# A change to a kernel

A Trainium2 kernel in Tile for eight cores. Each change is traced through the code before it is run; then its result is given, and at the end why.

## The reference

~~~python
import math
import jax, jax.numpy as jnp
from jax import lax
import numpy as np
D_MODEL = 1024
BATCH = 1
SEQ = 1024
DEPTH = 1
CHUNK = 64
N_META = 16
N_HEADS = 8
HEAD_DIM = 64
V_HEAD_DIM = 2 * HEAD_DIM
ATT_QK = N_HEADS * 2 * HEAD_DIM
ATT_V = N_HEADS * V_HEAD_DIM
CONV_CH = D_MODEL
CONV_K = 31
D_FF = 2816
FFN_CONV_K = 3
QB = 128
NEG_INF = -1e30
IN_COLS = 2 * ATT_QK + ATT_V + 2 * CONV_CH + 2 * D_MODEL
kernel_name = "hybrid_diffattn_conformer_conv_stream_block"
def _rms(x, w, eps=1e-6):
    xf = x.astype(jnp.float32)
    y = xf * lax.rsqrt(jnp.mean(xf * xf, axis=-1, keepdims=True) + eps)
    return (y * w.astype(jnp.float32)).astype(x.dtype)
def _layernorm(x, w, b, eps=1e-5):
    xf = x.astype(jnp.float32)
    mu = jnp.mean(xf, axis=-1, keepdims=True)
    xc = xf - mu
    y = xc * lax.rsqrt(jnp.mean(xc * xc, axis=-1, keepdims=True) + eps)
    return (y * w.astype(jnp.float32) + b.astype(jnp.float32)).astype(x.dtype)
def _causal_dwconv(x, w, b):
    k, c = w.shape
    y = lax.conv_general_dilated(
        x, w[:, None, :].astype(x.dtype), window_strides=(1,), padding=[(k - 1, 0)],
        dimension_numbers=('NWC', 'WIO', 'NWC'), feature_group_count=c)
    return y + b.astype(x.dtype)
def _diff_attention(q, k, v, lam, cid):
    b, lp = q.shape[0], q.shape[1]
    nblk = lp // QB
    qf = q.astype(jnp.float32) * (HEAD_DIM ** -0.5)
    kf = k.astype(jnp.float32)
    vf = v.astype(jnp.float32)
    def block(i):
        start = i * QB
        qb = lax.dynamic_slice_in_dim(qf, start, QB, axis=1)
        qc = lax.dynamic_slice_in_dim(cid, start, QB, axis=0)
        s = jnp.einsum('bqhmd,bkhmd->bhmqk', qb, kf)
        mask = cid[None, :] <= qc[:, None]
        p = jax.nn.softmax(jnp.where(mask, s, NEG_INF), axis=-1)
        a = p[:, :, 0] - lam * p[:, :, 1]
        return jnp.einsum('bhqk,bkhe->bqhe', a, vf)
    o = lax.map(block, jnp.arange(nblk))
    return jnp.moveaxis(o, 0, 1).reshape(b, lp, N_HEADS, V_HEAD_DIM)
def setup_float32(seed: int = 0) -> dict:
    key = jax.random.key(0)
    ks = jax.random.split(key, 24)
    f32 = jnp.float32
    nrm = lambda k, shape, scale: (jax.random.normal(k, shape, f32) * scale)
    gain = lambda k, shape: 1.0 + 0.05 * jax.random.normal(k, shape, f32)
    L = DEPTH
    return {
        "x": nrm(ks[0], (BATCH, SEQ, D_MODEL), 1.0),
        "meta_tokens": nrm(ks[1], (N_META, D_MODEL), 0.5),
        "norm_mix_w": gain(ks[2], (L, D_MODEL)),
        "w_in": nrm(ks[3], (L, D_MODEL, IN_COLS), D_MODEL ** -0.5),
        "lambda_q1": nrm(ks[4], (L, HEAD_DIM), 0.1),
        "lambda_k1": nrm(ks[5], (L, HEAD_DIM), 0.1),
        "lambda_q2": nrm(ks[6], (L, HEAD_DIM), 0.1),
        "lambda_k2": nrm(ks[7], (L, HEAD_DIM), 0.1),
        "subln_w": gain(ks[8], (L, V_HEAD_DIM)),
        "conv_dw_w": nrm(ks[9], (L, CONV_K, CONV_CH), CONV_K ** -0.5),
        "conv_dw_b": nrm(ks[10], (L, CONV_CH), 0.02),
        "conv_ln_w": gain(ks[11], (L, CONV_CH)),
        "conv_ln_b": nrm(ks[12], (L, CONV_CH), 0.02),
        "w_conv_out": nrm(ks[13], (L, CONV_CH, D_MODEL), CONV_CH ** -0.5),
        "w_out": nrm(ks[14], (L, D_MODEL, D_MODEL), D_MODEL ** -0.5),
        "norm_ffn_w": gain(ks[15], (L, D_MODEL)),
        "w_up": nrm(ks[16], (L, D_MODEL, 2 * D_FF), D_MODEL ** -0.5),
        "ffn_dw_w": nrm(ks[17], (L, FFN_CONV_K, 2 * D_FF), FFN_CONV_K ** -0.5),
        "ffn_dw_b": nrm(ks[18], (L, 2 * D_FF), 0.02),
        "w_down": nrm(ks[19], (L, D_FF, D_MODEL), D_FF ** -0.5),
        "norm_final_w": gain(ks[20], (D_MODEL,)),
    }
def reference_float32(x, meta_tokens, norm_mix_w, w_in, lambda_q1, lambda_k1, lambda_q2, lambda_k2,
              subln_w, conv_dw_w, conv_dw_b, conv_ln_w, conv_ln_b, w_conv_out, w_out,
              norm_ffn_w, w_up, ffn_dw_w, ffn_dw_b, w_down, norm_final_w):
    b, s, d = x.shape
    total = s + N_META
    lp = ((total + QB - 1) // QB) * QB
    meta = jnp.broadcast_to(meta_tokens[None].astype(x.dtype), (b, N_META, d))
    h = jnp.concatenate([meta, x], axis=1)
    h = jnp.pad(h, ((0, 0), (0, lp - total), (0, 0)))
    pos = jnp.arange(lp)
    cid = jnp.where(pos < N_META, 0, (pos - N_META) // CHUNK + 1)
    splits = [ATT_QK, 2 * ATT_QK, 2 * ATT_QK + ATT_V,
              2 * ATT_QK + ATT_V + 2 * CONV_CH, 2 * ATT_QK + ATT_V + 2 * CONV_CH + D_MODEL]
    for l in range(DEPTH):
        lambda_init = 0.8 - 0.6 * math.exp(-0.3 * l)
        n = _rms(h, norm_mix_w[l])
        z = n @ w_in[l]
        q, k, v, glu, g_att, g_conv = jnp.split(z, splits, axis=-1)
        lam = (jnp.exp(jnp.sum(lambda_q1[l].astype(jnp.float32) * lambda_k1[l].astype(jnp.float32)))
               - jnp.exp(jnp.sum(lambda_q2[l].astype(jnp.float32) * lambda_k2[l].astype(jnp.float32)))
               + lambda_init)
        q = q.reshape(b, lp, N_HEADS, 2, HEAD_DIM)
        k = k.reshape(b, lp, N_HEADS, 2, HEAD_DIM)
        v = v.reshape(b, lp, N_HEADS, V_HEAD_DIM)
        o = _diff_attention(q, k, v, lam, cid)
        y_att = (_rms(o, subln_w[l]) * (1.0 - lambda_init)).reshape(b, lp, ATT_V).astype(h.dtype)
        u = glu[..., :CONV_CH] * jax.nn.sigmoid(glu[..., CONV_CH:])
        u = _causal_dwconv(u, conv_dw_w[l], conv_dw_b[l])
        u = jax.nn.silu(_layernorm(u, conv_ln_w[l], conv_ln_b[l]))
        y_conv = u @ w_conv_out[l]
        m = jax.nn.sigmoid(g_att) * y_att + jax.nn.sigmoid(g_conv) * y_conv
        h = h + m @ w_out[l]
        n2 = _rms(h, norm_ffn_w[l])
        up = _causal_dwconv(n2 @ w_up[l], ffn_dw_w[l], ffn_dw_b[l])
        gate, val = jnp.split(up, 2, axis=-1)
        h = h + (jax.nn.silu(gate) * val) @ w_down[l]
    out = _rms(h, norm_final_w)
    return out[:, N_META:N_META + s]
_drawn_inputs = setup_float32
def setup_float32(seed=0):
    import zlib
    import numpy as np
    out = dict(_drawn_inputs(seed))
    spreads = {}
    factors = {'lambda_k1': 4.194,
     'lambda_q2': 4.465,
     'conv_dw_b': 4.839,
     'conv_ln_w': 2.966,
     'conv_ln_b': 8.0,
     'ffn_dw_b': 4.263,
     'subln_w': 3.628,
     'norm_ffn_w': 2.941}
    for name, (base, spread) in spreads.items():
        noise = np.random.default_rng([zlib.crc32(name.encode()), seed]).standard_normal(out[name].shape)
        drawn = base * np.exp(spread * noise) if base else spread * noise
        out[name] = __import__('jax').numpy.asarray(drawn.astype(out[name].dtype))
    for name, factor in factors.items():
        out[name] = (out[name] * factor).astype(out[name].dtype)
    return out
def setup_inputs():
    return {k: jnp.asarray(v).astype(jnp.bfloat16) for k, v in setup_float32(0).items()}
def reference(**inputs):
    out = reference_float32(**{k: v.astype(jnp.float32) for k, v in inputs.items()})
    return jax.tree.map(lambda v: v.astype(jnp.bfloat16), out)
~~~

## The kernel

This version passes the check below. Parts that the changes do not touch are left out, as marked.

~~~python
import concourse.bass as bass
import concourse.tile as tile
from concourse import mybir
from concourse.masks import make_identity
BF = mybir.dt.bfloat16
F32 = mybir.dt.float32
ACT = mybir.ActivationFunctionType
ALU = mybir.AluOpType
AX = mybir.AxisListType
GROUPS = [list(range(8))]
NP = 1040
CHUNKS = [(0, 400), (400, 784), (784, 1040)]
SEC = {"q": 0, "k": 1, "v": 2, "ga": 3, "gb": 4, "gatt": 5, "gconv": 6}
# ... lines 14 to 19 left out
def kernel(tc, ins, outs):
    nc = tc.nc
    V, S, G, T, SY = nc.vector, nc.scalar, nc.gpsimd, nc.tensor, nc.sync
    x = ins["x"]
    out = outs[0]
    pid = SY.partition_id()
    from contextlib import ExitStack
    with ExitStack() as es:
        arena = es.enter_context(tc.tile_pool(name="arena", bufs=1))
        const = es.enter_context(tc.tile_pool(name="const", bufs=1))
        work = es.enter_context(tc.tile_pool(name="work", bufs=1))
        small = es.enter_context(tc.tile_pool(name="small", bufs=4))
        att_es = ExitStack()
        dram = es.enter_context(tc.tile_pool(name="dram", bufs=1, space=bass.MemoryType.DRAM))
        rot = att_es.enter_context(tc.tile_pool(name="rot", bufs=2))
        att = att_es.enter_context(tc.tile_pool(name="att", bufs=1))
# ... lines 36 to 44 stand in the diff
        w_o = arena.tile([128, 8, 1024], BF, name="w_o", offset=16384)
        nT = arena.tile([128, 8, NP], BF, name="nT", offset=90112)
        wi = {}
        for n, s in SEC.items():
            wi[n] = arena.tile([128, 8, 128], BF, name=f"wi_{n}", offset=106752 + 2048 * s)
        XOFF = 32768
        U4OFF = 121088
        ident = const.tile([128, 128], BF, name="ident")
        make_identity(nc, ident[:])
        ones_inv = const.tile([128, 128], BF, name="ones_inv")
        V.memset(ones_inv[:], 1.0 / 1024)
        identf = const.tile([128, 128], F32, name="identf")
        V.tensor_copy(identf[:], ident[:])
        onesf = const.tile([128, 128], F32, name="onesf")
# ... lines 59 to 64 stand in the diff
            n = o.shape[0]
# ... lines 66 to 72 stand in the diff
        V.memset(vec1[:], 0.0)
        V.memset(vec2[:], 0.0)
        def rows(name, n):
            a = ins[name]
            a = a[0] if len(a.shape) == 2 else a
            return a.rearrange("(r c) -> r c", c=128)
        for j in range(8):
            xt.append(arena.tile([128, 1024], BF, name=f"x{j}", offset=XOFF + 2048 * j))
            (S if j % 2 else SY).dma_start(xt[j][:], x[0, 128 * j:128 * (j + 1), :])
            if j == 1:
                S.dma_start(vec1[0:8, :], rows("norm_mix_w", 8))
        def load_wi(n):
            src = ins["w_in"][0].rearrange("(k p) c -> p k c", p=128)
            SY.dma_start(wi[n][:], src[:, :, bass.ds(pid * 128 + SEC[n] * 1024, 128)])
        for n in ["gb", "ga", "k", "q", "v", "gconv", "gatt"]:
            load_wi(n)
        cw = const.tile([8, 4, 128], BF, name="cw")
        V.memset(cw[:], 0.0)
        wsrc = ins["conv_dw_w"][0]
        SY.dma_start(cw[0:7], wsrc[0:28, :].rearrange("(s r) c -> s r c", r=4))
        SY.dma_start(cw[7:8, 0:3], wsrc[28:31, :].rearrange("(s r) c -> s r c", r=3))
        lam4 = const.tile([128, 4, 64], BF, name="lam4")
        for q, n in enumerate(["lambda_q1", "lambda_k1", "lambda_q2", "lambda_k2"]):
            SY.dma_start(lam4[:, q, :], ins[n][0:1, :].to_broadcast([128, 64]))
        SY.dma_start(vec1[8:16, :], rows("conv_ln_w", 8))
        SY.dma_start(vec1[16:24, :], rows("conv_ln_b", 8))
        SY.dma_start(vec1[24:32, :], rows("norm_ffn_w", 8))
        SY.dma_start(vec1[32:76, :], rows("ffn_dw_b", 44))
        SY.dma_start(vec1[76:77, :], ins["conv_dw_b"][:, :])
        SY.dma_start(vec1[77:78, :], ins["subln_w"][:, :])
# ... lines 103 to 176 stand in the diff
        T.transpose(pv2[:], vec2[:], ident[:])
        V.tensor_copy(VC2[:], pv2[:, 0:88])
        lnh = const.tile([128, 16], F32, name="lnh")
        V.tensor_single_scalar(lnh[:], VC1[:, 8:24], 0.5, ALU.mult)
        subw = const.tile([128, 1], F32, name="subw")
        V.tensor_single_scalar(subw[:], VC1[:, 77:78], 0.8, ALU.mult)
        wffn = VC1[:, 24:32]
        bff = VC1[:, 32:76]
        cb = VC1[:, 76:77]
        fw = [VC1[:, 80:124], VC2[:, 0:44], VC2[:, 44:88]]
        lp = const.tile([128, 2, 64], F32, name="lp")
        V.tensor_tensor(lp[:], lam4[:, 0::2, :], lam4[:, 1::2, :], ALU.mult)
        ls = const.tile([128, 2], F32, name="ls")
        V.tensor_reduce(ls[:], lp[:], AX.X, ALU.add)
        le = const.tile([128, 2], F32, name="le")
        S.activation(le[:], ls[:], ACT.Exp)
        nlam = const.tile([128, 1], F32, name="nlam")
        V.tensor_scalar(nlam[:], le[:, 1:2], le[:, 0:1], -0.2, ALU.subtract, ALU.add)
        cw4 = const.tile([128, 4, 8], F32, name="cw4")
        pc = psf([128, 4, 8], BF, "pc")
        cwg = const.tile([8, 4, 4, 32], BF, name="cwg")
        V.tensor_copy(cwg[:], cw[:].rearrange("s r (g c) -> s g r c", g=4))
        for g in range(4):
            T.transpose(pc[:, g, :], cwg[:, g].rearrange("s r c -> s (r c)"), ident[0:8, 0:8])
        V.tensor_single_scalar(cw4[:], pc[:], 0.5, ALU.mult)
        m32 = const.tile([128, 32], BF, name="m32")
        V.tensor_copy(m32[0:32], ident[0:32, 0:32])
        for r in range(1, 4):
            V.tensor_copy(m32[32 * r:32 * r + 32], ident[32 * r:32 * r + 32, 32 * r:32 * r + 32])
        WC = const.tile([128, 32, 32], BF, name="WC")
        G.tensor_tensor(WC[:], m32[:].unsqueeze(1).to_broadcast([128, 32, 32]),
                        cw4[:].rearrange("p g s -> p (g s)").unsqueeze(2).to_broadcast([128, 32, 32]), ALU.mult)
        def windows(dst, c):
            t0, t1 = CHUNKS[c]
            lo = max(t0, 16)
            s0 = (lo - 16) // 128
            n = (t1 - lo) // 128
# ... lines 214 to 326 stand in the diff
                for g in range(4):
                    T.matmul(p[32 * g:32 * g + 32, 0:n], WC[:, g * 8 + s, :], U4[:, g, t0 + 4 * s:t0 + 4 * s + n],
                             start=(s == 0), stop=(s == 7), tile_position=(0, 32 * g))
            dst, off = windows(S1[:, :, 0, :], c)
# ... lines 331 to 343 stand in the diff
            tc.add_manual_dep(d.ins, w_in_flight[-3 if len(w_in_flight) > 2 else 0].ins.name,
                              mybir.DependencyInfo(mybir.DependencyClass.Sync, mybir.DependencyReason.DATA),
                              reason="pace")
            w_in_flight.append(d)
        for w, n in ((w_co, "w_conv_out"), (w_o, "w_out")):
            src = ins[n][0].rearrange("(k p) c -> p k c", p=128)
            for k in range(0, 8, 2):
                load_w(w[:, k:k + 2, :], src[:, k:k + 2, :])
        wu_src = ins["w_up"][0].rearrange("(k p) c -> p k c", p=128)
        wu = {}
        for b in range(11):
            for h in range(2):
                idx = 2 * b + h
                off = 32768 + 4096 * idx if idx < 14 else 90112 + 4096 * (idx - 14)
                wu[b, h] = arena.tile([128, 8, 256], BF, name=f"wu{idx}", offset=off)
# ... lines 359 to 361 left out
        for b in range(11):
            load_wu(b)
        b8 = lambda a: a.unsqueeze(1).to_broadcast([128, 8, 130])
        def tstat(p, c, src):
            for o, lo in ((0, 2), (1, 0)):
                for k in range(8):
                    T.matmul(p[:, c + o:c + o + 1], src[:, k, lo:lo + 128], ones_inv[:, 0:1], start=(k == 0), stop=(k == 7))
        def spread(p, col):
            L = work.tile([128, 128], F32, name="L")
            V.tensor_scalar(L[:], onesf[:], col[:, 0:1], None, ALU.mult)
            L2 = work.tile([2, 128], F32, name="L2")
# ... lines 373 to 425 stand in the diff
                    x[0].rearrange("(s t) d -> s t d", t=128)[0:7, 126:128, :])
        xl = work.tile([128, 1024], BF, name="xl", tag="xl")
        xh = work.tile([2, 1024], BF, name="xh")
# ... lines 429 to 447 stand in the diff
        hsq = work.tile([128, 8, 130], BF, name="hsq", tag="usq")
        hw = work.tile([128, 8, 130], F32, name="hw", tag="R1")
        def post_o(j, n, p):
            V.scalar_tensor_tensor(h2[:, j:j + n, :], p, 0.5, xT[:, j:j + n, :], ALU.mult, ALU.add)
            S.activation(hsq[:, j:j + n, :], h2[:, j:j + n, :], ACT.Square)
            V.tensor_tensor(hw[:, j:j + n, :], h2[:, j:j + n, :], wffn[:, j:j + n].unsqueeze(2).to_broadcast([128, n, 130]),
                            ALU.mult)
        dmajor(w_o, mT, post_o)
        pms = psf([128, 2], F32, "pms")
        tstat(pms, 0, hsq)
        r2 = work.tile([128, 2], F32, name="r2")
        V.tensor_single_scalar(r2[:], pms[:], 1e-6, ALU.add)
        for a in range(2):
            G.tensor_tensor(r2[:, a:a + 1], r2[:, a:a + 1], mhalf[:], ALU.pow)
        pr2 = psf([128, 130], F32, "pr2")
        spread(pr2, r2)
        n2 = work.tile([128, 8, 130], BF, name="n2", tag="thz")
        for k in (0, 4):
            V.tensor_tensor(n2[:, k:k + 4, :], hw[:, k:k + 4, :], pr2[:].unsqueeze(1).to_broadcast([128, 4, 130]), ALU.mult)
        hb = work.tile([128, 8, 128], BF, name="hb", tag="m2")
        S.copy(hb[:], h2[:, :, 2:130])
        psum_es.close()
        att_es.close()
        rot = es.enter_context(tc.tile_pool(name="ffn", bufs=2, reuse_waits="tile"))
        wd_src = ins["w_down"][0].rearrange("(i p) c -> p i c", p=128)
        wd = []
        for b in range(11):
            off = 122880 + 4096 * b if b < 3 else 4096 * (b - 3)
            t = arena.tile([128, 2, 1024], BF, name=f"wd{b}", offset=off)
            wd.append(t)
            SY.dma_start(t[:], wd_src[:, 2 * b:2 * b + 2, :])
        wf = const.tile([128, 1024], BF, name="wf")
        SY.dma_start(wf[:], ins["norm_final_w"][:].unsqueeze(0).to_broadcast([128, 1024]))
        with tc.tile_pool(name="pa", bufs=1, space=bass.MemoryType.PSUM) as pa, \
                tc.tile_pool(name="pu", bufs=6, space=bass.MemoryType.PSUM) as pu:
            acc = pa.tile([128, 1024], F32, name="acc")
            for i in range(22):
# ... lines 485 to 487 left out
                for h in range(2):
                    for k in range(8):
                        T.matmul(p[:, h, :], wu[b, h][:, k, o:o + 128], n2[:, k, :], start=(k == 0), stop=(k == 7))
                for h in range(2):
                    ci = 22 * h + i
                    g0 = rot.tile([128, 128], F32, name=f"g0{h}")
                    S.activation(g0[:], p[:, h, 2:130], ACT.Identity, bias=bff[:, ci:ci + 1], scale=fw[2][:, ci:ci + 1])
                    g1 = rot.tile([128, 128], F32, name=f"g1{h}")
                    V.scalar_tensor_tensor(g1[:], p[:, h, 1:129], fw[1][:, ci:ci + 1], g0[:], ALU.mult, ALU.add)
                    g2 = rot.tile([128, 128], F32, name=f"g2{h}")
                    V.scalar_tensor_tensor(g2[:], p[:, h, 0:128], fw[0][:, ci:ci + 1], g1[:], ALU.mult, ALU.add)
                    res.append(g2)
                sg = rot.tile([128, 128], F32, name="sg")
                S.activation(sg[:], res[0][:], ACT.Silu)
                aT = rot.tile([128, 128], BF, name="aT")
                G.tensor_tensor(aT[:], sg[:], res[1][:], ALU.mult)
                for h in range(2):
                    T.matmul(acc[:, 512 * h:512 * h + 512], aT[:], wd[i // 2][:, i % 2, 512 * h:512 * h + 512],
                             start=(i == 0), stop=False, skip_group_check=True)
                if i == 1:
                    for j in range(8):
                        T.matmul(acc[:, 128 * j:128 * j + 128], hb[:, j, :], ident[:], start=False, stop=False,
                                 skip_group_check=True)
# ... lines 511 to 515 left out
            fin = work.tile([128, 1024], BF, name="fin", tag="xl")
            V.scalar_tensor_tensor(fin[:], acc[:], frs[:], wf[:], ALU.mult, ALU.mult)
        fall = arena.tile([128, 8, 1024], BF, name="fall", offset=90112)
        with tc.collective(replica_groups=GROUPS, shared_outs=[fall[:]], sems=1) as cc:
            inc = cc.remote_dma_broadcast_einops(fall[:], fin[:], remote_sem=cc.sems[0], repeat="R p f -> S p R f")
            cc.wait_inc(cc.sems[0], inc, acquire=[fall[:]])
# ... lines 522 to 524 left out
~~~

## The check

Each version is built for the chip and then run in the instruction-level simulator with its race detector on. The run must end, and the outputs must be finite and agree with the reference within bounds. A version can fail by a data race, a semaphore race, a deadlock, NaN or inf, wrong values, a read of memory that it has not written, or a refusal by the build. The simulator fills memory that was never written with NaN and refuses most reads of bytes that still belong to an earlier tile. Tile gives a tile its slot at its first write; tiles of one tag take their slots in the order in which the code first writes them, while other ready work may be reordered; a deadlock over slots is found when the kernel is built. The race detector takes semaphore waits and drains, with what follows from them, as order. Queue order serves between TensorE's matmuls and transposes, except in the row-tile case below; on another engine it does not order a compute instruction's write after an earlier compute instruction's read, whatever the distance. It also counts as data races, when nothing orders them, two engines on one PSUM bank and 32-partition quadrant, reads included; two matmuls from different row tiles of one tiling mode into one bank and quadrant; and two Pool instructions in which different Q7 cores both read or both write the same 16 partitions, the cores being counted from each operand's start partition. A wait on an engine's compute instruction covers its earlier compute instructions. Most reads of SBUF or PSUM bytes last written under another tensor's name are refused, padding included.

## Change 1, to the kernel above

~~~diff
--- before.py
+++ after.py
@@ -36,9 +36,12 @@
         psum_es = ExitStack()
         pb = psum_es.enter_context(tc.tile_pool(name="pb", bufs=2, space=bass.MemoryType.PSUM))
         pa_ = psum_es.enter_context(tc.tile_pool(name="pa_", bufs=2, space=bass.MemoryType.PSUM))
-        pf_ = psum_es.enter_context(tc.tile_pool(name="pf_", bufs=2, space=bass.MemoryType.PSUM))
+        po_ = psum_es.enter_context(tc.tile_pool(name="po_", bufs=1, space=bass.MemoryType.PSUM))
+        pf_ = psum_es.enter_context(tc.tile_pool(name="pf_", bufs=1, space=bass.MemoryType.PSUM))
         def psa(shape, dt, name):
             return pa_.tile(shape, dt, name=name, tag="a")
+        def pso(shape, dt, name):
+            return po_.tile(shape, dt, name=name, tag="o")
         def psf(shape, dt, name):
             return pf_.tile(shape, dt, name=name, tag="f")
         w_co = arena.tile([128, 8, 1024], BF, name="w_co", offset=0)
@@ -59,6 +62,8 @@
         V.memset(onesf[:], 1.0)
         eps6 = const.tile([128, 1], F32, name="eps6")
         V.memset(eps6[:], 1e-6)
+        warm = const.tile([128, 1], F32, name="warm")
+        S.activation(warm[:], eps6[:], ACT.Tanh)
         mhalf = const.tile([128, 1], F32, name="mhalf")
         V.memset(mhalf[:], -0.5)
         def rpow(o, i, eps):
@@ -66,7 +71,7 @@
             G.tensor_single_scalar(o, i, eps, ALU.add)
             G.tensor_tensor(o, o, mhalf[:n], ALU.pow)
         xt = []
-        xm = rot.tile([16, 1024], BF, name="xm", tag="xn")
+        xm = arena.tile([16, 1024], BF, name="xm", offset=49152)
         SY.dma_start(xm[:], ins["meta_tokens"][:, :])
         vec1 = const.tile([128, 128], BF, name="vec1")
         vec2 = const.tile([128, 128], BF, name="vec2")
@@ -103,74 +108,106 @@
         SY.dma_start(vec1[80:124, :], ins["ffn_dw_w"][0, 0].rearrange("(r c) -> r c", c=128))
         SY.dma_start(vec2[0:44, :], ins["ffn_dw_w"][0, 1].rearrange("(r c) -> r c", c=128))
         last_vec = SY.dma_start(vec2[44:88, :], ins["ffn_dw_w"][0, 2].rearrange("(r c) -> r c", c=128))
+        man = tc.manual_schedule(engines={mybir.EngineType.PE, mybir.EngineType.Activation, mybir.EngineType.DVE})
+        man.__enter__()
         VC1 = const.tile([128, 128], F32, name="VC1")
         VC2 = const.tile([128, 88], F32, name="VC2")
         wmix = const.tile([128, 8], F32, name="wmix")
-        def norm_T(xtile, n, p0):
+        upad = arena.tile([128, 1072], BF, name="upad", offset=129664)
+        S1 = work.tile([128, 8, 2, 130], BF, name="S1")
+        S2 = work.tile([128, 8, 130], BF, name="S2")
+        kT = att.tile([128, NP], BF, name="kT")
+        qT = att.tile([128, NP], BF, name="qT")
+        sa = att.tile([128, NP], BF, name="sa")
+        vx = att.tile([128, 9, 128], BF, name="vx")
+        V.memset(upad[:, 0:30], 0.0)
+        V.memset(upad[:, 1070:1072], 0.0)
+        def norm_A(xtile, n):
             sq = rot.tile([128, 1024], BF, name="sqj", tag="at")
             ss = small.tile([128, 1], F32, name="ss")
             S.activation(sq[:n], xtile[:n], ACT.Square, scale=1.0 / 32, accum_out=ss[:n])
             rs = small.tile([128, 1], F32, name="rs")
             rpow(rs[:n], ss[:n], 1e-6)
-            dg = small.tile([128, 128], BF, name="dg")
-            V.tensor_scalar(dg[:n, :n], ident[:n, :n], rs[:n], None, ALU.mult)
-            pt = pb.tile([128, 8, 128], F32, name="pt", tag="s")
+            return rs
+        def norm_B(xtile, n, p0, rs):
+            xn = rot.tile([128, 1024], BF, name="xn")
+            V.tensor_scalar(xn[:n], xtile[:n], rs[:n], None, ALU.mult)
+            pt = pb.tile([128, 8, 128], BF, name="pt", tag="s")
             for k in range(8):
-                T.matmul(pt[:, k, :n], xtile[:n, 128 * k:128 * (k + 1)], dg[:n, :n], start=True, stop=True)
-            V.tensor_tensor(nT[:, :, p0:p0 + n], pt[:, :, :n], wmix[:].unsqueeze(2).to_broadcast([128, 8, n]), ALU.mult)
-        pv = psa([128, 8], BF, "pv")
-        T.transpose(pv[:], vec1[0:8, :], ident[0:8, 0:8])
-        V.tensor_copy(wmix[:], pv[:])
-        upad = arena.tile([128, 1072], BF, name="upad", offset=129664)
-        V.memset(upad[:, 0:30], 0.0)
-        V.memset(upad[:, 1070:1072], 0.0)
+                T.transpose(pt[:, k, :n], xn[:n, 128 * k:128 * (k + 1)], ident[:n, :n])
+            V.tensor_copy(nT[:, :, p0:p0 + n], pt[:, :, :n])
+        def scale_wi(n):
+            if n == "gb":
+                for k in range(8):
+                    S.mul(wi[n][:, k, :], wi[n][:, k, :], wmix[:, k:k + 1])
+            else:
+                G.tensor_tensor(wi[n][:], wi[n][:], wmix[:].unsqueeze(2).to_broadcast([128, 8, 128]), ALU.mult)
+        PS = [psa, psf, psa, pso]
         alt = [0]
-        def proj(n, c):
-            t0, t1 = CHUNKS[c]
+        def pbank(name):
             alt[0] += 1
-            p = (psa if alt[0] % 2 else psf)([128, 512], F32, f"pj_{n}{c}")
+            return PS[alt[0] % 4]([128, 512], F32, name)
+        def proj(n, c, mk=pbank):
+            t0, t1 = CHUNKS[c]
+            p = mk(f"pj_{n}{c}") if mk is pbank else mk([128, 512], F32, f"pj_{n}{c}")
             for k in range(8):
                 T.matmul(p[:, 0:t1 - t0], wi[n][:, k, :], nT[:, k, t0:t1], start=(k == 0), stop=(k == 7))
             return p[:, 0:t1 - t0]
-        def glu(c):
-            t0, t1 = CHUNKS[c]
-            pbb = proj("gb", c)
+        ths = {}
+        def do_gb(c):
+            t0, t1 = CHUNKS[c]
             th = rot.tile([128, 400], BF, name="thb")
-            S.activation(th[:, 0:t1 - t0], pbb, ACT.Tanh, scale=0.5)
-            pa = proj("ga", c)
-            V.scalar_tensor_tensor(upad[:, 30 + t0:30 + t1], th[:, 0:t1 - t0], 1.0, pa, ALU.add, ALU.mult)
-        norm_T(xt[0], 128, 16)
-        norm_T(xm, 16, 0)
-        for j in range(1, 8):
-            norm_T(xt[j], 128, 16 + 128 * j)
-            if j in (2, 5, 7):
-                glu({2: 0, 5: 1, 7: 2}[j])
+            S.activation(th[:, 0:t1 - t0], proj("gb", c), ACT.Tanh, scale=0.5)
+            ths[c] = th
+        def do_ga(c):
+            t0, t1 = CHUNKS[c]
+            V.scalar_tensor_tensor(upad[:, 30 + t0:30 + t1], ths[c][:, 0:t1 - t0], 1.0, proj("ga", c), ALU.add, ALU.mult)
+        def do_k(c):
+            t0, t1 = CHUNKS[c]
+            V.tensor_copy(kT[:, t0:t1], proj("k", c))
+        def do_q(c):
+            t0, t1 = CHUNKS[c]
+            S.activation(qT[:, t0:t1], proj("q", c), ACT.Copy, scale=0.125)
+        xtl = [(xt[0], 128, 16), (xm, 16, 0)] + [(xt[j], 128, 16 + 128 * j) for j in range(1, 8)]
+        pvm = psf([128, 8], BF, "pvm")
+        rss = [norm_A(xtl[0][0], xtl[0][1])]
+        T.transpose(pvm[:], vec1[0:8, :], ident[0:8, 0:8])
+        V.tensor_copy(wmix[:], pvm[:])
+        after = {3: [(do_gb, 0)], 4: [(do_ga, 0)], 5: [(do_k, 0)], 6: [(do_q, 0), (do_gb, 1)], 7: [(do_ga, 1)]}
+        for a in range(9):
+            if a + 1 < 9:
+                rss.append(norm_A(xtl[a + 1][0], xtl[a + 1][1]))
+            if a == 2:
+                scale_wi("gb")
+                scale_wi("ga")
+            if a == 3:
+                scale_wi("k")
+                scale_wi("q")
+            norm_B(*xtl[a], rss[a])
+            for f, c in after.get(a, []):
+                f(c)
+        for n in ("v", "gatt", "gconv"):
+            scale_wi(n)
         U4 = arena.tile([128, 4, 1068], BF, name="U4", offset=U4OFF)
-        last_u4 = None
-        for g in range(4):
-            for r in range(4):
-                o, i = U4[32 * r:32 * r + 32, g, :], upad[32 * g:32 * g + 32, r:r + 1068]
-                if r < 2:
-                    V.tensor_copy(o, i)
-                else:
-                    last_u4 = SY.dma_start(o, i)
-        S1 = work.tile([128, 8, 2, 130], BF, name="S1")
-        S2 = work.tile([128, 8, 130], BF, name="S2")
-        kT = att.tile([128, NP], BF, name="kT")
-        qT = att.tile([128, NP], BF, name="qT")
-        for c, (t0, t1) in enumerate(CHUNKS):
-            V.tensor_copy(kT[:, t0:t1], proj("k", c))
-        for c, (t0, t1) in enumerate(CHUNKS):
-            S.activation(qT[:, t0:t1], proj("q", c), ACT.Copy, scale=0.125)
-        vx = att.tile([128, 9, 128], BF, name="vx")
-        for g, kts in enumerate([[0, 1, 2, 3], [4, 5, 6, 7], [8]]):
-            p = (psa if g % 2 else psf)([128, 4, 128], F32, f"pv_{g}")
-            for a, kt in enumerate(kts):
-                p0 = 16 + 128 * kt if kt < 8 else 0
-                for k in range(8):
-                    T.matmul(p[:, a, :], nT[:, k, p0:p0 + 128], wi["v"][:, k, :], start=(k == 0), stop=(k == 7))
-            V.tensor_copy(vx[:, kts[0]:kts[-1] + 1, :], p[:, 0:len(kts), :])
-        pv1 = psf([128, 128], BF, "pv1")
+        fence = [None]
+        def build_u4(rs):
+            for g in range(4):
+                for r in rs:
+                    o, i = U4[32 * r:32 * r + 32, g, :], upad[32 * g:32 * g + 32, r:r + 1068]
+                    if r < 2:
+                        V.tensor_copy(o, i)
+                    else:
+                        fence[0] = SY.dma_start(o, i)
+        do_gb(2)
+        do_ga(2)
+        build_u4([2, 3])
+        do_k(1)
+        do_q(1)
+        do_k(2)
+        do_q(2)
+        build_u4([0, 1])
+        last_u4 = fence[0]
+        pv1 = psa([128, 128], BF, "pv1")
         T.transpose(pv1[:], vec1[:], ident[:])
         V.tensor_copy(VC1[:], pv1[:])
         pv2 = psf([128, 128], BF, "pv2")
@@ -214,113 +251,26 @@
             return dst[:, s0:s0 + n, 2:130], lo - t0
         def v3(p, off, n):
             return p[:, off:off + 128 * n].rearrange("p (n f) -> p n f", f=128)
-        maskq = const.tile([128, 128], BF, name="maskq")
-        maskk = const.tile([128, 64], BF, name="maskk")
-        G.memset(maskq[:], 0.0)
-        for m in range(2):
-            G.memset(maskq[64 * m:64 * m + 1, 0:64], -1e30)
-        G.memset(maskk[:], 1.0)
-        P = []
-        for m in range(2):
-            for a in range(2):
-                t = att.tile([128, 1152], BF, name=f"P{m}{a}")
-                P.append(t)
-        def attend(i):
-            if i < 0:
-                nq, q0, nk = 16, 0, 0
-            else:
-                nq, q0, nk = 128, 16 + 128 * i, 128 * (i + 1)
-            n = nk + 16
-            buf = i % 2
-            split = n > 1024
-            sps = [pb.tile([128, 1024], F32, name=f"s{m}", tag="s") for m in range(2)]
-            mt = [psa([128, 16], F32, f"smeta{m}") for m in range(2)] if split else None
-            nmx = small.tile([128, 2], F32, name="nmx")
-            l2 = small.tile([128, 2], F32, name="l2")
-            rl = small.tile([128, 2], F32, name="rl")
-            pieces = []
-            for k0 in range(0, nk, 512):
-                pieces.append((k0, min(512, nk - k0)))
-            for m in range(2):
-                G.memset(P[2 * m + buf][:nq, n:nk + 128], 0.0)
-            for (k0, kn) in pieces:
-                for m in range(2):
-                    mm = slice(64 * m, 64 * m + 64)
-                    last = k0 + kn == nk
-                    T.matmul(sps[m][:nq, k0:k0 + kn], qT[mm, q0:q0 + nq], kT[mm, 16 + k0:16 + k0 + kn],
-                             start=True, stop=not last, skip_group_check=True)
-            for m in range(2):
-                mm = slice(64 * m, 64 * m + 64)
-                if nk:
-                    T.matmul(sps[m][:nq, nk - 64:nk], maskq[mm, :], maskk[mm, :], start=False, stop=True,
-                             skip_group_check=True)
-                dst = mt[m][:nq, :] if split else sps[m][:nq, nk:nk + 16]
-                T.matmul(dst, qT[mm, q0:q0 + nq], kT[mm, 0:16], start=True, stop=True, skip_group_check=True)
-            for m in range(2):
-                Pm = P[2 * m + buf]
-                nn = nk if split else n
-                V.tensor_reduce(nmx[:nq, m:m + 1], sps[m][:nq, 0:nn], AX.X, ALU.max, negate=True)
-            if split:
-                nm2 = small.tile([128, 2], F32, name="nm2")
-                for m in range(2):
-                    V.tensor_reduce(nm2[:nq, m:m + 1], mt[m][:nq], AX.X, ALU.max, negate=True)
-                V.tensor_tensor(nmx[:nq], nmx[:nq], nm2[:nq], ALU.min)
-                l3 = small.tile([128, 2], F32, name="l3")
-            for m in range(2):
-                Pm = P[2 * m + buf]
-                nn = nk if split else n
-                S.activation(Pm[:nq, 0:nn], sps[m][:nq, 0:nn], ACT.Exp, bias=nmx[:nq, m:m + 1],
-                             accum_out=l2[:nq, m:m + 1])
-                if split:
-                    S.activation(Pm[:nq, nk:nk + 16], mt[m][:nq, :], ACT.Exp, bias=nmx[:nq, m:m + 1],
-                                 accum_out=l3[:nq, m:m + 1])
-            if split:
-                V.tensor_tensor(l2[:nq], l2[:nq], l3[:nq], ALU.add)
-            V.reciprocal(rl[:nq], l2[:nq])
-            D0 = rot.tile([128, 128], BF, name="D0")
-            D1 = rot.tile([128, 128], BF, name="D1")
-            V.tensor_scalar(D0[:nq, :nq], ident[:nq, :nq], rl[:nq, 0:1], None, ALU.mult)
-            V.tensor_scalar(D1[:nq, :nq], ident[:nq, :nq], rl[:nq, 1:2], nlam[:nq], ALU.mult, ALU.mult)
-            nt = (i + 1) + 1
-            ATs = rot.tile([128, 9, 128], BF, name="ATs", tag="at")
-            for g0 in range(0, nt, 4):
-                gn = min(4, nt - g0)
-                pat = psa([128, 4, 128], F32, "pat")
-                for a in range(gn):
-                    kt = g0 + a
-                    T.matmul(pat[:, a, :nq], P[buf][:nq, 128 * kt:128 * kt + 128], D0[:nq, :nq], start=True, stop=False)
-                    T.matmul(pat[:, a, :nq], P[2 + buf][:nq, 128 * kt:128 * kt + 128], D1[:nq, :nq], start=False, stop=True)
-                (S.copy if (g0 // 4) % 2 else V.tensor_copy)(ATs[:, g0:g0 + gn, :nq], pat[:, 0:gn, :nq])
-            po = psa([128, 128], F32, "po")
-            for kt in range(nt):
-                vt = kt if kt < nt - 1 else 8
-                T.matmul(po[:nq, :], ATs[:, kt, :nq], vx[:, vt, :], start=(kt == 0), stop=(kt == nt - 1))
-            osq = rot.tile([128, 128], F32, name="osq")
-            oss = small.tile([128, 1], F32, name="oss")
-            S.activation(osq[:nq], po[:nq, :], ACT.Square, scale=128 ** -0.5, accum_out=oss[:nq])
-            ors = small.tile([128, 1], F32, name="ors")
-            rpow(ors[:nq], oss[:nq], 1e-6)
-            on = rot.tile([128, 128], BF, name="on")
-            V.tensor_scalar(on[:nq], po[:nq, :], ors[:nq], None, ALU.mult)
-            pot = psa([128, 128], BF, "pot")
-            T.transpose(pot[:, :nq], on[:nq, :], ident[:nq, :nq])
-            if i < 0:
-                V.scalar_tensor_tensor(S2[:, 0, 0:2], pot[:, 14:16], subw[:], sa[:, 14:16], ALU.mult, ALU.mult)
-            else:
-                V.scalar_tensor_tensor(S2[:, i, 2:130], pot[:], subw[:], sa[:, q0:q0 + 128], ALU.mult, ALU.mult)
-        sa = att.tile([128, NP], BF, name="sa")
-        for c, (t0, t1) in enumerate(CHUNKS):
-            S.activation(sa[:, t0:t1], proj("gatt", c), ACT.Tanh, scale=0.5)
-        V.tensor_single_scalar(sa[:], sa[:], 1.0, ALU.add)
-        attend(7)
-        for c, (t0, t1) in enumerate(CHUNKS):
-            p = proj("gconv", c)
+        def do_v(g, mk):
+            kts = [[0, 1, 2, 3], [4, 5, 6, 7], [8]][g]
+            p = mk([128, 4, 128], F32, f"pv_{g}")
+            for a, kt in enumerate(kts):
+                p0 = 16 + 128 * kt if kt < 8 else 0
+                for k in range(8):
+                    T.matmul(p[:, a, :], nT[:, k, p0:p0 + 128], wi["v"][:, k, :], start=(k == 0), stop=(k == 7))
+            (S.copy if g == 1 else V.tensor_copy)(vx[:, kts[0]:kts[-1] + 1, :], p[:, 0:len(kts), :])
+        def do_gatt(c):
+            t0, t1 = CHUNKS[c]
+            S.activation(sa[:, t0:t1], proj("gatt", c, psf), ACT.Tanh, scale=0.5)
+            G.tensor_single_scalar(sa[:, t0:t1], sa[:, t0:t1], 1.0, ALU.add)
+        def do_gconv(c):
+            p = proj("gconv", c, psf)
             dst, off = windows(S1[:, :, 1, :], c)
             S.activation(dst, v3(p, off, dst.shape[1]), ACT.Tanh, scale=0.5)
             if c == 0:
                 S.activation(S1[:, 0, 1, 0:2], p[:, 14:16], ACT.Tanh, scale=0.5)
-        V.tensor_copy(S1[:, 1:8, 1, 0:2], S1[:, 0:7, 1, 128:130])
-        for c, (t0, t1) in enumerate(CHUNKS):
+        def do_conv(c):
+            t0, t1 = CHUNKS[c]
             n = t1 - t0
             p = psf([128, 512], F32, f"cv{c}")
             for s in range(8):
@@ -331,13 +281,118 @@
             S.activation(dst, v3(p, off, dst.shape[1]), ACT.Identity, bias=cb)
             if c == 0:
                 S.activation(S1[:, 0, 0, 0:2], p[:, 14:16], ACT.Identity, bias=cb)
-        V.tensor_copy(S1[:, 1:8, 0, 0:2], S1[:, 0:7, 0, 128:130])
         R1 = work.tile([128, 8, 2, 130], BF, name="R1", tag="R1")
-        with tc.collective(replica_groups=GROUPS, shared_outs=[R1[:]], sems=1) as cc:
-            inc = cc.remote_dma_broadcast_einops(
-                R1[:].rearrange("p r a f -> p r (a f)"), S1[:].rearrange("p r a f -> p r (a f)"),
-                remote_sem=cc.sems[0], rearrange="R p S f -> S p R f")
-            cc.wait_inc(cc.sems[0], inc, acquire=[R1[:]])
+        def ex1():
+            G.tensor_copy(S1[:, 1:8, 0, 0:2], S1[:, 0:7, 0, 128:130])
+            G.tensor_copy(S1[:, 1:8, 1, 0:2], S1[:, 0:7, 1, 128:130])
+            with tc.collective(replica_groups=GROUPS, shared_outs=[R1[:]], sems=1) as cc:
+                inc = cc.remote_dma_broadcast_einops(
+                    R1[:].rearrange("p r a f -> p r (a f)"), S1[:].rearrange("p r a f -> p r (a f)"),
+                    remote_sem=cc.sems[0], rearrange="R p S f -> S p R f")
+                cc.wait_inc(cc.sems[0], inc, acquire=[R1[:]])
+        maskq = const.tile([128, 128], BF, name="maskq")
+        maskk = const.tile([128, 64], BF, name="maskk")
+        G.memset(maskq[:], 0.0)
+        for m in range(2):
+            G.memset(maskq[64 * m:64 * m + 1, 0:64], -1e30)
+        G.memset(maskk[:], 1.0)
+        P = [att.tile([128, 1152], BF, name=f"P{a}") for a in range(4)]
+        OB = pso([128, 512], F32, "OB")
+        OBb = OB[:].bitcast(BF)
+        class Tl:
+            def __init__(self, n, i):
+                self.i, self.buf = i, n % 2
+                self.nq, self.q0, self.nk = (16, 0, 0) if i < 0 else (128, 16 + 128 * i, 128 * (i + 1))
+                self.n = self.nk + 16
+                self.split = self.n > 1024
+                self.nt = i + 2
+                self.nmx = small.tile([128, 2], F32, name="nmx")
+                self.l2 = small.tile([128, 2], F32, name="l2")
+                self.cc = small.tile([128, 1], F32, name="cc")
+                self.e0 = small.tile([128, 1], F32, name="e0")
+                self.D1 = rot.tile([128, 128], BF, name="D1")
+                self.ATs = rot.tile([128, 9, 128], BF, name="ATs", tag="at")
+                self.oss = small.tile([128, 1], F32, name="oss")
+                self.ors = small.tile([128, 1], F32, name="ors")
+                self.po = OB[:, 128 * self.buf:128 * self.buf + 128]
+                self.pot = OBb[:, 512 + 128 * self.buf:640 + 128 * self.buf]
+                self.sp = {}
+            def mt(self, m):
+                return OB[:, 400 + 16 * m:416 + 16 * m]
+            def S(self, m):
+                nq, q0, nk = self.nq, self.q0, self.nk
+                mm = slice(64 * m, 64 * m + 64)
+                sp = self.sp[m] = pb.tile([128, 1024], F32, name=f"s{m}", tag="s")
+                G.memset(P[2 * m + self.buf][:nq, self.n:nk + 128], 0.0)
+                for k0 in range(0, nk, 512):
+                    kn = min(512, nk - k0)
+                    T.matmul(sp[:nq, k0:k0 + kn], qT[mm, q0:q0 + nq], kT[mm, 16 + k0:16 + k0 + kn],
+                             start=True, stop=k0 + kn < nk, skip_group_check=True)
+                if nk:
+                    T.matmul(sp[:nq, nk - 64:nk], maskq[mm, :], maskk[mm, :], start=False, stop=True,
+                             skip_group_check=True)
+                dst = self.mt(m)[:nq] if self.split else sp[:nq, nk:nk + 16]
+                T.matmul(dst, qT[mm, q0:q0 + nq], kT[mm, 0:16], start=True, stop=True, skip_group_check=True)
+            def mx(self, m):
+                nq = self.nq
+                nn = self.nk if self.split else self.n
+                V.tensor_reduce(self.nmx[:nq, m:m + 1], self.sp[m][:nq, 0:nn], AX.X, ALU.max, negate=True)
+                if self.split:
+                    nm2 = small.tile([128, 1], F32, name="nm2")
+                    V.tensor_reduce(nm2[:], self.mt(m), AX.X, ALU.max, negate=True)
+                    V.tensor_tensor(self.nmx[:, m:m + 1], self.nmx[:, m:m + 1], nm2[:], ALU.min)
+            def ex(self, m):
+                nq = self.nq
+                Pm = P[2 * m + self.buf]
+                nn = self.nk if self.split else self.n
+                S.activation(Pm[:nq, 0:nn], self.sp[m][:nq, 0:nn], ACT.Exp, bias=self.nmx[:nq, m:m + 1],
+                             accum_out=self.l2[:nq, m:m + 1])
+                if self.split:
+                    l3 = small.tile([128, 1], F32, name="l3")
+                    S.activation(Pm[:nq, nn:nn + 16], self.mt(m), ACT.Exp, bias=self.nmx[:nq, m:m + 1],
+                                 accum_out=l3[:nq])
+                    V.tensor_tensor(self.l2[:nq, m:m + 1], self.l2[:nq, m:m + 1], l3[:nq], ALU.add)
+            def c0(self):
+                nq = self.nq
+                V.tensor_tensor(self.cc[:nq], self.l2[:nq, 0:1], nlam[:nq], ALU.mult)
+                G.tensor_scalar(self.e0[:nq], self.l2[:nq, 0:1], self.l2[:nq, 0:1], 1e-6, ALU.mult, ALU.mult)
+            def d1(self):
+                nq = self.nq
+                rl = small.tile([128, 1], F32, name="rl")
+                V.reciprocal(rl[:nq], self.l2[:nq, 1:2])
+                V.tensor_scalar(self.D1[:nq, :nq], ident[:nq, :nq], self.cc[:nq], rl[:nq], ALU.mult, ALU.mult)
+            def AT(self, g0, eng):
+                nq = self.nq
+                gn = min(4, self.nt - g0)
+                if gn <= 0:
+                    return
+                pat = psa([128, 4, 128], F32, "pat")
+                for a in range(gn):
+                    ks = slice(128 * (g0 + a), 128 * (g0 + a) + 128)
+                    T.matmul(pat[:, a, :nq], P[self.buf][:nq, ks], ident[:nq, :nq], start=True, stop=False)
+                    T.matmul(pat[:, a, :nq], P[2 + self.buf][:nq, ks], self.D1[:nq, :nq], start=False, stop=True)
+                eng(self.ATs[:, g0:g0 + gn, :nq], pat[:, 0:gn, :nq])
+            def AV(self):
+                nq, nt = self.nq, self.nt
+                for kt in range(nt):
+                    T.matmul(self.po[:nq, :], self.ATs[:, kt, :nq], vx[:, kt if kt < nt - 1 else 8, :],
+                             start=(kt == 0), stop=(kt == nt - 1), skip_group_check=True)
+            def sq(self):
+                nq = self.nq
+                osq = rot.tile([128, 128], F32, name="osq")
+                S.activation(osq[:nq], self.po[:nq], ACT.Square, scale=128 ** -0.5, accum_out=self.oss[:nq])
+                G.tensor_tensor(self.ors[:nq], self.oss[:nq], self.e0[:nq], ALU.add)
+                G.tensor_tensor(self.ors[:nq], self.ors[:nq], mhalf[:nq], ALU.pow)
+            def fin(self):
+                nq, i = self.nq, self.i
+                on = rot.tile([128, 128], BF, name="on")
+                V.tensor_scalar(on[:nq], self.po[:nq], self.ors[:nq], None, ALU.mult)
+                T.transpose(self.pot[:, :nq], on[:nq, :], ident[:nq, :nq])
+                if i < 0:
+                    V.scalar_tensor_tensor(S2[:, 0, 0:2], self.pot[:, 14:16], subw[:], sa[:, 14:16], ALU.mult, ALU.mult)
+                else:
+                    V.scalar_tensor_tensor(S2[:, i, 2:130], self.pot, subw[:], sa[:, self.q0:self.q0 + 128],
+                                           ALU.mult, ALU.mult)
         w_in_flight = [last_u4, last_vec]
         def load_w(dst, src):
             d = SY.dma_start(dst, src)
@@ -373,53 +428,52 @@
             V.tensor_scalar(L2[:], onesf[0:2, :], col[0:2, 1:2], None, ALU.mult)
             T.matmul(p[:, 2:130], L[:], identf[:], start=True, stop=True)
             T.matmul(p[:, 0:2], L2[:], identf[0:2, 0:2], start=True, stop=True)
-        def ln_branch():
-            usq = work.tile([128, 8, 130], BF, name="usq", tag="usq")
+        usq = work.tile([128, 8, 130], BF, name="usq", tag="usq")
+        z = work.tile([128, 8, 130], F32, name="z", tag="z")
+        thz = work.tile([128, 8, 130], BF, name="thz", tag="thz")
+        st = work.tile([128, 4], F32, name="st")
+        var = work.tile([128, 2], F32, name="var")
+        prs = work.tile([128, 2, 130], F32, name="prs")
+        def ln1():
             S.activation(usq[:], R1[:, :, 0, :], ACT.Square)
+        def ln2():
             pst = psf([128, 4], F32, "pst")
             tstat(pst, 0, R1[:, :, 0, :])
             tstat(pst, 2, usq)
-            st = work.tile([128, 4], F32, name="st")
             V.tensor_copy(st[:], pst[:])
-            var = work.tile([128, 2], F32, name="var")
             V.tensor_tensor(var[:], st[:, 0:2], st[:, 0:2], ALU.mult)
             V.tensor_tensor(var[:], st[:, 2:4], var[:], ALU.subtract)
             V.tensor_scalar(var[:], var[:], 0.0, 1e-5, ALU.max, ALU.add)
             for a in range(2):
                 G.tensor_tensor(var[:, a:a + 1], var[:, a:a + 1], mhalf[:], ALU.pow)
+        def ln3():
             V.tensor_tensor(st[:, 0:2], st[:, 0:2], var[:], ALU.mult)
             pr = psf([128, 2, 130], F32, "pr")
             spread(pr[:, 0, :], var)
             spread(pr[:, 1, :], st)
-            z = work.tile([128, 8, 130], F32, name="z", tag="z")
-            V.tensor_tensor(z[:], R1[:, :, 0, :], b8(pr[:, 0, :]), ALU.mult)
-            V.tensor_tensor(z[:], z[:], b8(pr[:, 1, :]), ALU.subtract)
-            thz = work.tile([128, 8, 130], BF, name="thz", tag="thz")
+            S.copy(prs[:], pr[:])
+        def ln4():
+            V.tensor_tensor(z[:], R1[:, :, 0, :], b8(prs[:, 0, :]), ALU.mult)
+        def ln5():
+            V.tensor_tensor(z[:], z[:], b8(prs[:, 1, :]), ALU.subtract)
             for k in range(8):
-                V.tensor_scalar(z[:, k, :], z[:, k, :], lnh[:, k:k + 1], lnh[:, 8 + k:9 + k], ALU.mult, ALU.add)
+                S.activation(z[:, k, :], z[:, k, :], ACT.Identity, scale=lnh[:, k:k + 1], bias=lnh[:, 8 + k:9 + k])
             S.activation(thz[:], z[:], ACT.Tanh)
+        def ln6():
             V.scalar_tensor_tensor(usq[:], thz[:], 1.0, z[:], ALU.add, ALU.mult)
-            return usq
         m2 = work.tile([128, 8, 130], BF, name="m2", tag="m2")
         def dmajor(w, rhs, post):
             for n, j0 in enumerate((0, 3, 6)):
                 jn = min(3, 8 - j0)
-                p = psf([128, 3, 130], F32, "dm")
+                p = (psa if n % 2 else psf)([128, 3, 130], F32, "dm")
                 for a in range(jn):
                     for k in range(8):
                         T.matmul(p[:, a, :], w[:, k, 128 * (j0 + a):128 * (j0 + a + 1)], rhs[:, k, :],
                                  start=(k == 0), stop=(k == 7))
                 post(j0, jn, p[:, 0:jn, :])
         def conv_out():
-            zz = ln_branch()
-            dmajor(w_co, zz, lambda j, n, p: V.scalar_tensor_tensor(
+            dmajor(w_co, usq, lambda j, n, p: V.scalar_tensor_tensor(
                 m2[:, j:j + n, :], R1[:, j:j + n, 1, :], 1.0, p, ALU.add, ALU.mult))
-        attend(6)
-        attend(5)
-        attend(4)
-        conv_out()
-        for i in (3, 2, 1, 0, -1):
-            attend(i)
         hh = dram.tile([16, 1024], BF, name="hh")
         G.dma_start(hh[0:2, :], ins["meta_tokens"][14:16, :])
         G.dma_start(hh[2:16, :].rearrange("(s t) d -> s t d", t=2),
@@ -429,19 +483,74 @@
         SY.dma_start(xl[:], x[0, bass.ds(pid * 128, 128), :])
         SY.dma_start(xh[:], hh[bass.ds(pid * 2, 2), :])
         xT = work.tile([128, 8, 130], BF, name="xT")
-        pt = psf([128, 8, 128], BF, "ptl")
-        for k in range(8):
-            T.transpose(pt[:, k, :], xl[:, 128 * k:128 * (k + 1)], ident[:])
-        S.copy(xT[:, :, 2:130], pt[:])
-        pt2 = psf([128, 8, 2], BF, "ptl2")
-        for k in range(8):
-            T.transpose(pt2[:, k, :], xh[:, 128 * k:128 * (k + 1)], ident[0:2, 0:2])
-        S.copy(xT[:, :, 0:2], pt2[:])
+        def local_x():
+            pt = psf([128, 8, 128], BF, "ptl")
+            for k in range(8):
+                T.transpose(pt[:, k, :], xl[:, 128 * k:128 * (k + 1)], ident[:])
+            S.copy(xT[:, :, 2:130], pt[:])
+            pt2 = psf([128, 8, 2], BF, "ptl2")
+            for k in range(8):
+                T.transpose(pt2[:, k, :], xh[:, 128 * k:128 * (k + 1)], ident[0:2, 0:2])
+            S.copy(xT[:, :, 0:2], pt2[:])
+        vcp, scp = V.tensor_copy, S.copy
+        order = [7, 6, 5, 4, 3, 2, 1, 0, -1]
+        fill = [
+            [lambda: do_gatt(0), lambda: do_gatt(1), lambda: do_gatt(2)],
+            [lambda: do_conv(0), lambda: do_conv(1), lambda: do_conv(2)],
+            [lambda: do_gconv(0), lambda: do_gconv(1), lambda: do_gconv(2)],
+            [ex1, local_x],
+            [],
+            [ln1, ln2],
+            [ln3, ln4],
+            [ln5, ln6],
+            [],
+        ]
+        cur = Tl(0, order[0])
+        cur.S(0)
+        cur.mx(0)
+        cur.S(1)
+        cur.ex(0)
+        do_v(0, psa)
+        cur.mx(1)
+        cur.ex(1)
+        do_v(1, psf)
+        do_v(2, psa)
+        prev = None
+        for n in range(9):
+            f = list(fill[n])
+            nxt = Tl(n + 1, order[n + 1]) if n < 8 else None
+            fl = lambda: f.pop(0)() if f else None
+            cur.c0()
+            if nxt:
+                nxt.S(0)
+                nxt.mx(0)
+            cur.d1()
+            fl()
+            if nxt:
+                nxt.S(1)
+                nxt.ex(0)
+            cur.AT(0, vcp)
+            if nxt:
+                nxt.mx(1)
+            cur.AT(4, scp)
+            cur.AT(8, vcp)
+            if prev:
+                prev.fin()
+            fl()
+            cur.AV()
+            if nxt:
+                nxt.ex(1)
+            cur.sq()
+            fl()
+            prev, cur = cur, nxt
+        prev.fin()
         V.tensor_copy(S2[:, 1:8, 0:2], S2[:, 0:7, 128:130])
         R2 = work.tile([128, 8, 130], BF, name="R2")
         with tc.collective(replica_groups=GROUPS, shared_outs=[R2[:]], sems=1) as cc:
             inc = cc.remote_dma_broadcast_einops(R2[:], S2[:], remote_sem=cc.sems[0], rearrange="R p S f -> S p R f")
             cc.wait_inc(cc.sems[0], inc, acquire=[R2[:]])
+        conv_out()
+        man.__exit__(None, None, None)
         mT = work.tile([128, 8, 130], BF, name="mT")
         V.tensor_tensor(mT[:], m2[:], R2[:], ALU.add)
         h2 = work.tile([128, 8, 130], F32, name="h2", tag="z")
~~~

### Trace

1. Hunks in order.
   - Pools: `pf_` drops to 1 buffer, `po_` (1 buffer, tag "o") is new.
   - `warm` is a Tanh whose result is unused.
   - `xm` moves from rot tag "xn" to arena offset 49152.
   - Front end: manual order on PE, Activation and DVE. `norm_A`/`norm_B` scale x and transpose it. `wmix` moves from `nT` into `wi`. Projections rotate over psa/psf/pso.
   - Attention becomes class `Tl`; `OB` (one bank) holds po, pot and mt; normalisation by l0 is dropped and `e0` added.
   - Layernorm is split into `ln1`..`ln6` with `prs`.
   - The loop with `fill` replaces the `attend` calls; `conv_out` moves behind the second exchange.

2. PSUM space. `pb` is 2 x [128,1024] F32, that is 2 x 2 banks = 4. `pa_` has 2, `po_` 1, `pf_` 1. The total is 8 of 8 banks. The bf16 `pt` needs 2 KiB and fits the "s" slot.

3. SBUF space. `prs` adds 2*130*4 = 1040 B. `dg` (4 x 256) and `D0` (2 x 256) go away. Growth is negligible. `xm` sits at 49152 = 32768 + 8*2048, directly behind `x7`. Its only overlap is `wu4` at 32768+16384, written later.

4. Norm arithmetic. `xn` = x*rs, transposed in bf16 into bf16, as the transpose requires. For `xm` only `pt[:, k, :16]` is written, and `pt[:, :, :n]` is read. The count 16 is even, so bf16 pairs land in place. The gain goes onto row d of each weight: `wi[n]` is [128 (d), k, c] and `wmix[:, k]` matches. gb and ga are scaled at a=2 and first used at a=3 and a=4. k and q are scaled at a=3 and used at a=5 and a=6. v, gatt and gconv are scaled after the loop, before use. `wmix` is written before the loop. Each weight is scaled exactly once.

5. Is `nT` complete when a chunk is projected? `xtl[3]` is xt[2] at 272..400, so chunk 0 is ready at a=3. `xtl[6]` is xt[5] at 656..784, so chunk 1 is ready at a=6. Chunk 2 follows the loop. `upad` gets 30..1070 plus both memsets; `r:r+1068` ends at 1071 at most. Closed.

6. Slots in manual order: can a first write need a release issued later on the same engine?
   - `pbank` goes psf, psa, pso, psa; every result is read by the next traced instruction. `pvm`, `pv2`, `pc`, `cv`, `pst`, `pr`, `ptl` and `dm` are likewise drained before the next psf tile.
   - `pb`: `nxt.S(0)` takes the slot read by `cur.ex(0)`, issued an iteration earlier. `nxt.S(1)` takes the one read by `cur.ex(1)`, also earlier.
   - `small` has 4 buffers, and at most prev, cur and nxt hold `oss`, `ors`, `e0`. `ATs`, `D1`, `thb` and `xn` have 2 and overlap by at most 2.
   - `OB` is first written by tile 7's mt, after the last pso projection. No later call uses `pso`.

7. Weight loads. `load_wu` is traced before the main loop, yet `wu14`..`wu21` lie at 90112..122880, over `nT`, `wi` and the start of `U4`, which `do_v`, `do_gatt`, `do_gconv` and `do_conv` read later in the trace. Could they be overwritten early? A tile gets its slot at its first write, and the tile's release depends on all its accessors, later traced ones included. So these loads wait until `do_gconv(2)` in n=2. Could that close a cycle? The loads are consumed by the FFN, after `man.__exit__`. Behind them on SY stand `xl` and `xh`, consumed by `local_x` in n=3, after n=2. Nothing before n=2 needs those loads, so even strict SY order makes progress. The body of `load_wu` is left out.

8. Layout of `OB`, in fp32 columns: po 0..256; pot is bf16 512..768, that is 256..384; mt is 400..432. They are disjoint. Accumulation: `AV` runs as one unbroken PE group per tile. `fin`'s transpose, which clears the bank's bits, comes before `cur.AV` begins. mt is written only for i=7 (n = 1040 > 1024), before any `AV`. No open group loses its bits.

9. Row tiles. mt(0) comes from `qT[0:64]` and mt(1) from `qT[64:128]`: two row tiles into one bank and the same quadrants, where queue order does not serve. Formerly each had its own psa bank. What lies between? The order is `cur.S(0)`, `cur.mx(0)`, `cur.S(1)`. `mx(0)` includes `V.tensor_reduce(nm2[:], self.mt(m), ...)`, a DVE read that waits for the mt(0) matmul. The mt(1) matmul then touches the same bank of the same tensor, and Tile serialises any same-bank pair of two engines within a tensor. Hence mt(0) → DVE read → mt(1): a semaphore chain exists. It closes on the position of `mx(0)`.

10. Other engines on `OB`: ACT `sq`, DVE `fin` and PE `AV` touch one tensor; the same bank rule orders them, ACT-DVE read pairs included. The PSUM page of the Trainium skill makes such pairs collide if left unordered. `OBb` is a bitcast view of `OB`, not a new tile.

11. Score bits: each piece starts with `start=True`, the mask adds with `start=False`, and the meta matmul with `start=True` comes after the mask. Clearing bits then leaves the data. For i=-1 there are no pieces or mask, only columns 0..16.

12. P contents. Tile 7: 0..1024 and 1024..1040 by Exp, 1040..1152 zeroed. Tile 3: n = 528, zero 528..640. Tile -1: 0..16 by Exp, 16..128 zero on 16 rows. `AT` reads exactly `nt*128` columns: 1152, 640, 128. All are written. `buf = n % 2` alternates with the order.

13. New scaling. o' = P0 V + (l0*nlam/l1) P1 V = l0*o. `e0` = l0²*1e-6. Then o'*(mean(o'²)+e0)^-0.5 = o*(mean(o²)+1e-6)^-0.5. `l2` column 0 is complete, `l3` included, before `c0`. Values are right.

14. Fill order. n=0 runs three `do_gatt`, and the first `fin` reading `sa` is in n=1. n=1 runs conv, n=2 gconv, n=3 `ex1`, which needs both. `windows` gives s0 = 0, 3, 6 and n = 3, 3, 2, covering S1 0..7; `ex1` fills the halo columns of 1..7, and c=0 those of 0. R1 is read from n=5. `pop(0)` drains at most three entries, and there are three `fl()` calls.

15. Pool instructions. New ones start at partition 0, read SBUF only, and touch no PSUM. The `maskq[64:65]` memset still overlaps an earlier memset by a different core, and Tile's write-after-write tracking covers that. The `G.tensor_copy` halo moves are disjoint. Pool waiting in the collective stalls every core alike.

16. Names and operands. Inside `Tl` methods, `S` resolves to the scalar engine, since class scope is not visible there; `cur.S` is the method. `rot` is rebound only after the last `Tl` call. `S.mul` with a [128,1] scale is a pointer scale, which ACTIVATE takes.

17. Layernorm. `prs` copies `pr` before `ln4`/`ln5`. `usq` is finished in n=7 and read by `conv_out`. `hsq` (tag "usq"), `n2` ("thz"), `h2` ("z"), `hb` ("m2") and `hw` ("R1") are all first written after their predecessors' last reads.

18. Weighing. The riskiest new access is the mt(1) matmul into the bank mt(0) used from another row tile, closed by `mx(0)` between `S(0)` and `S(1)`. Next come the early-traced `wu` writes over `nT`, closed by release after all accessors. What remains is builder behaviour around manual order and the collectives within it. The forecast is a pass.

Verdict before the run: it passes the check (chance of passing: 75 in 100).

### Result

The version passed the check.

## Why change 1 passed

A near version gave wrong values:

~~~text
AssertionError: relative error 3.629922e-02 > 2e-2
assert 0.036299221840787876 < 0.02
~~~

From that version to this one:

~~~diff
--- before.py
+++ after.py
@@ -183,8 +183,9 @@
             if a == 3:
                 scale_wi("k")
+                scale_wi("q")
             norm_B(*xtl[a], rss[a])
             for f, c in after.get(a, []):
                 f(c)
-        for n in ("q", "v", "gatt", "gconv"):
+        for n in ("v", "gatt", "gconv"):
             scale_wi(n)
         U4 = arena.tile([128, 4, 1068], BF, name="U4", offset=U4OFF)
~~~

The gain of the norm now sits in the weights: `norm_B` writes `nT` without `wmix`, so each `wi[n]` must be multiplied before its first projection. The rule is in the code: a projection takes the weights as the program has left them at that point, and Tile orders the write after an earlier read, never ahead of it.

The place most easily broken is `q`. `after` holds `6: [(do_q, 0), (do_gb, 1)]`, so chunk 0 (positions 0 to 400) is projected inside the norm loop at a=6. `scale_wi("q")` under `if a == 3:` precedes it; `k`, used at a=5, is scaled there too.

The near version scaled `q` only in the list after the loop. There `do_q(0)` read bare weights, while `do_q(1)` and `do_q(2)` came after scaling. The first 400 of 1040 query columns lacked `norm_mix_w`, a gain drawn as 1 + 0.05 × normal. Nothing races and nothing becomes NaN; the scores are merely off. That fits `relative error 3.629922e-02 > 2e-2`. The message names no tensor, but the two versions differ only in where `q` is scaled.

On a chip. No chip run of this version is shown, and a pass in the simulator leaves that open.

The trace in hindsight. The forecast was right. Step 4 decided it: it checked each weight's scaling against its first use, with q scaled at a=3 and used at a=6, the very order the near version breaks. Step 15's "Pool waiting in the collective stalls every core alike" does not hold for `cc.wait_inc`: here, on `cc.sems[0]` and without `block_collective=True`, it executes nothing and holds no engine; later uses of the buffers in `acquire=` wait. Nothing else rested on it. Step 7 partly rested on the left-out body of `load_wu`, and step 18 left builder behaviour under manual order open; the pass settles both for the build and the simulator. The pass also bears out step 9's chain through `mx(0)`.

To carry over. When a gain is folded from an activation into several weights scaled in place, list for each weight its scaling and its earliest projection in program order, above all where some chunks are projected inside an earlier loop.
